# A change to a kernel

A Trainium2 kernel in Tile. Each change is traced through the code before it is run; then its result is given, and at the end why.

## The inputs

From the reference program:

~~~python
D_MODEL = 1024
BATCH = 1
SEQ = 512
DEPTH = 2
CHUNK = 64
N_META = 16
Q_BLOCK = 128
N_A = max(1, DEPTH // 2)
N_B = DEPTH - N_A
N_HEADS = 8
A_HEAD_DIM = D_MODEL // N_HEADS
A_KV_HEADS = 2
IDX_HEADS = 8
IDX_DIM = 64
TOPK_MAX = 256
A_Q = N_HEADS * A_HEAD_DIM
A_KV = A_KV_HEADS * A_HEAD_DIM
A_IDXQ = IDX_HEADS * IDX_DIM
A_SPLITS = [A_Q, A_Q + A_KV, A_Q + 2 * A_KV, A_Q + 2 * A_KV + A_IDXQ,
            A_Q + 2 * A_KV + A_IDXQ + IDX_DIM]
A_IN = A_Q + 2 * A_KV + A_IDXQ + IDX_DIM + IDX_HEADS
B_HEAD_DIM = D_MODEL // (2 * N_HEADS)
B_V_DIM = 2 * B_HEAD_DIM
B_Q = 2 * N_HEADS * B_HEAD_DIM
B_KV = 2 * N_HEADS * B_HEAD_DIM + N_HEADS * B_V_DIM
REL_BUCKETS = 32
REL_MAX_DIST = 128
D_FF = 2816
CONV_W = 3
EPS = 1e-6
NEG_INF = -1e30
FAR_CHUNK = 1 << 30
kernel_name = "yoco_dsa_diffattn_convffn_trunk"
_drawn_inputs = setup_inputs
def setup_inputs(seed: int = 0) -> dict:
    key = jax.random.key(seed)
    ks = jax.random.split(key, 26)
    f32 = jnp.float32
    def nrm(k, shape, scale):
        return jax.random.normal(k, shape, f32) * scale
    def gain(k, shape):
        return 1.0 + 0.05 * jax.random.normal(k, shape, f32)
    return {
        "x": nrm(ks[0], (BATCH, SEQ, D_MODEL), 1.0),
        "meta_tokens": nrm(ks[1], (N_META, D_MODEL), 1.0),
        "rel_table": nrm(ks[2], (REL_BUCKETS, N_HEADS), 0.5),
        "ln_attn_g": gain(ks[3], (DEPTH, D_MODEL)),
        "ln_ffn_g": gain(ks[4], (DEPTH, D_MODEL)),
        "w_in_a": nrm(ks[5], (N_A, D_MODEL, A_IN), D_MODEL ** -0.5),
        "w_o_a": nrm(ks[6], (N_A, A_Q, D_MODEL), A_Q ** -0.5),
        "qn_a": gain(ks[7], (N_A, A_HEAD_DIM)),
        "kn_a": gain(ks[8], (N_A, A_HEAD_DIM)),
        "kv_norm_g": gain(ks[9], (D_MODEL,)),
        "w_kv_b": nrm(ks[10], (D_MODEL, B_KV), D_MODEL ** -0.5),
        "kn_b": gain(ks[11], (B_HEAD_DIM,)),
        "w_q_b": nrm(ks[12], (N_B, D_MODEL, B_Q), D_MODEL ** -0.5),
        "qn_b": gain(ks[13], (N_B, B_HEAD_DIM)),
        "lam_q1": nrm(ks[14], (N_B, B_HEAD_DIM), 0.1),
        "lam_k1": nrm(ks[15], (N_B, B_HEAD_DIM), 0.1),
        "lam_q2": nrm(ks[16], (N_B, B_HEAD_DIM), 0.1),
        "lam_k2": nrm(ks[17], (N_B, B_HEAD_DIM), 0.1),
        "subln_b": gain(ks[18], (N_B, B_V_DIM)),
        "w_o_b": nrm(ks[19], (N_B, N_HEADS * B_V_DIM, D_MODEL), (N_HEADS * B_V_DIM) ** -0.5),
        "w_up": nrm(ks[20], (DEPTH, D_MODEL, 2 * D_FF), D_MODEL ** -0.5),
        "conv_w": nrm(ks[21], (DEPTH, CONV_W, 2 * D_FF), CONV_W ** -0.5),
        "conv_b": nrm(ks[22], (DEPTH, 2 * D_FF), 0.01),
        "w_down": nrm(ks[23], (DEPTH, D_FF, D_MODEL), D_FF ** -0.5),
    }
def setup_inputs(seed=0):
    import zlib
    import numpy as np
    out = dict(_drawn_inputs(seed))
    spreads = {}
    factors = {'qn_a': 4.619,
     'kn_a': 4.793,
     'lam_q1': 200.0,
     'conv_b': 4.514,
     'kn_b': 3.111,
     'qn_b': 3.179,
     'subln_b': 2.944}
    for name, (base, spread) in spreads.items():
        noise = np.random.default_rng([zlib.crc32(name.encode()), seed]).standard_normal(out[name].shape)
        drawn = base * np.exp(spread * noise) if base else spread * noise
        out[name] = __import__('jax').numpy.asarray(drawn.astype(out[name].dtype))
    for name, factor in factors.items():
        out[name] = (out[name] * factor).astype(out[name].dtype)
    return out
~~~

## The kernel

This version passes the check below. Parts that the changes do not touch are left out, as marked.

~~~python
import heapq
import math
import concourse.bass as bass
import concourse.tile as tile
from concourse import mybir
from concourse._compat import with_exitstack
from concourse.masks import make_identity
F32 = mybir.dt.float32
F32R = mybir.dt.float32r
AF = mybir.ActivationFunctionType
OP = mybir.AluOpType
PSUM = bass.MemoryType.PSUM
# ... lines 13 to 15 left out
T = 528
NM = 16
NB = 4
HN = (272, 256)
# ... lines 20 to 27 left out
C_G = 0
# ... lines 29 to 45 left out
    def tile(self, shape, dt, tag, name, bufs=None):
        return self.p.tile(shape, dt, tag=tag, name=name, bufs=self.b[tag])
class Weights:
    RAW = 3
    RING = {"w": 3, "s": 2}
    def __init__(self, nc, pool, par):
        self.nc, self.pool, self.par = nc, pool, par
        self.units, self.loads, self.raw, self.out = [], [], {}, {}
        self.loaded = self.scaled = self.ready = self.taken = self.freed = 0
        self.held = {"w": 0, "s": 0}
        self.sums, self.summed = {}, 0
        self.extra = None
    def add(self, src, n=8, m=128, g=None, lo="v", fold=None):
        self.units.append(("c", (len(self.loads),), n, m, lo))
        self.loads.append((src, n, m, g, fold))
    def add_pair(self, a, b):
        r = (len(self.loads), len(self.loads) + 1)
        for kind in ("G", "S12", "S34", "A22"):
            self.units.append((kind, r, 8, 128, "p" if kind == "A22" else "v"))
        for src in (a, b):
            self.loads.append((src, 8, 128, None, None))
    def load(self):
        src, n, m, g, fold = self.loads[self.loaded]
        raw = self.pool.tile([128, 8, 128], F32, tag="raw", name="raw", bufs=self.RAW)
        dst = raw[:, :n, :m]
        self.nc.sync.dma_start(dst if fold is None else dst.rearrange("p (a k) c -> p a k c", a=fold), src)
        self.raw[self.loaded] = raw
        self.loaded += 1
    def scale(self):
        src, n, m, g, fold = self.loads[self.scaled]
        if g is not None:
# ... lines 77 to 81 left out
    def add_up(self):
        kind, rs = self.units[self.summed][:2]
        if self.ring(kind) == "s":
            g, v = (self.raw[r] for r in rs)
            t = self.extra.tile([128, 8, 128], F32, tag="S", name="S", bufs=2)
            add = self.nc.gpsimd.tensor_tensor
            if kind == "S12":
                add(t[:, 0:4], v[:, 0:4], v[:, 4:8], op=OP.add)
                add(t[:, 4:8], t[:, 0:4], g[:, 0:4], op=OP.subtract)
                self.s2 = t[:, 4:8]
            else:
                add(t[:, 0:4], g[:, 0:4], v[:, 0:4], op=OP.subtract)
                add(t[:, 4:8], g[:, 4:8], self.s2, op=OP.subtract)
            self.sums[self.summed] = t
        self.summed += 1
    def can_add_up(self):
# ... lines 98 to 100 left out
        if self.ring(kind) == "s":
            return self.extra is not None and rs[-1] < self.scaled and len(self.sums) < 2
        return True
    def split(self):
        nc = self.nc
        kind, rs, n, m, lo = self.units[self.ready]
        ring = self.ring(kind)
        pool, tag = (self.pool, "") if ring == "w" else (self.extra, "s")
        if ring == "s":
            r = self.sums.pop(self.ready)
# ... lines 111 to 115 left out
        hi = pool.tile([128, 8, 128], F32R, tag=tag + "hi", name="hi", bufs=self.RING[ring])
        lt = pool.tile([128, 8, 128], F32R, tag=tag + "lo", name="lo", bufs=self.RING[ring])
        nc.scalar.copy(hi[:, :n, :m], r)
        eng = nc.vector if lo == "v" else nc.gpsimd
        eng.tensor_tensor(lt[:, :n, :m], r, hi[:, :n, :m].bitcast(F32), op=OP.subtract)
# ... lines 121 to 123 left out
        self.out[self.ready] = (hi, lt)
        self.held[ring] += 1
        self.ready += 1
    def can_split(self):
# ... lines 128 to 131 left out
        if ring == "s" and self.extra is None:
# ... lines 133 to 160 left out
class Trunk:
# ... lines 162 to 167 left out
    def pool(self, name, bufs=1, space=None):
        kw = {} if space is None else {"space": space}
        return self.tc.tile_pool(name=name, bufs=bufs, **kw)
    def pe(self, us):
        self.clock += us
        if self.bg is not None:
# ... lines 174 to 177 left out
    def poll(self):
        while self.later and self.later[0][0] <= self.clock:
            heapq.heappop(self.later)[2]()
        while self.bg is not None and self.credit > 0:
# ... lines 182 to 190 left out
    def fill(self, us):
        end = self.clock + us
        while self.filler is not None and self.clock < end:
            try:
                if next(self.filler) is False:
# ... lines 196 to 201 left out
    def drain(self):
        while self.filler is not None:
            c = self.clock
            self.fill(1e6)
            assert self.filler is None or self.clock > c, "filler is blocked"
    def run(self, gen):
        for _ in gen:
            self.poll()
    def mm(self, out, w, x, k, s, kw=0, kx=0, m=128, start=0, first=False, last=False):
        c0 = start if s == 0 else 0
# ... lines 212 to 215 left out
        for p, (wi, xi) in enumerate(((0, 0), (0, 1), (1, 0))):
# ... lines 217 to 219 left out
    def lin(self, x, evac, n=8, m=128, start=0, halves=(0, 1), w=None, kw=0, kx=0, done=True, tag="sp"):
        if w is None:
# ... lines 222 to 230 left out
    def halves(self, name):
        return tuple(self.ps.tile([128, 512], F32, tag="one", name=name) for _ in range(2))
# ... lines 233 to 237 left out
    def setup(self):
# ... lines 239 to 255 left out
        for s in (1, 0):
            c = slice(HO[s], HO[s] + HN[s])
# ... lines 258 to 283 left out
    def plan_weights(self):
        a, add = self.a, self.wt.add
        add(a["w_in"][16][:, :, 0:72], m=72)
        for j in range(4):
            add(a["w_in"][12 + j], lo="v" if j < 2 else "p")
        for j in range(8, 12):
            add(a["w_in"][j], lo="p")
        for j in range(8):
            add(a["w_in"][j], lo="p")
        wo = a["w_o_a"].rearrange("(a m) p k c -> a p m k c", m=2)
        for g in range(2):
            for j in range(4):
                add(wo[j][:, :, 4 * g:4 * g + 4, :], lo="p" if g == 0 else "v", fold=2)
        self.plan_ffn(0)
        for p in range(4):
            for src, j, g in self.project_order(p):
                add(a[src][j], g=C_G + 8 * g)
# ... lines 301 to 323 left out
    def table(self, func, after=None):
        src = self.warm[:, 0:1] if after is None else after
        self.nc.scalar.activation(self.warm[:src.shape[0], 1:2], src, func, scale=0.0)
    def lam(self, tmp):
        nc, par = self.nc, self.par
        lam = tmp.tile([128, 4], F32, name="lam")
        junk = tmp.tile([128, 64], F32, name="junk")
        for s in range(2):
            c = C_LAM + 128 * s
            nc.vector.tensor_tensor_reduce(out=junk, in0=par[:, c:c + 64], in1=par[:, c + 64:c + 128],
                                           scale=1.0, scalar=0.0, op0=OP.mult, op1=OP.add,
                                           accum_out=lam[:, s:s + 1])
        nc.scalar.activation(lam[:, 0:2], lam[:, 0:2], AF.Exp)
        nc.vector.tensor_sub(lam[:, 2:3], lam[:, 1:2], lam[:, 0:1])
        nc.vector.tensor_scalar(self.nlam, lam[:, 2:3], 1.0, -LAM_INIT, op0=OP.mult, op1=OP.add)
    HALF_REL = ((0, 512), (512, NREL))
    def bias_table(self, ps, tmp):
        nc = self.nc
        b = ps.tile([128, 1024], F32, tag="sp", name="btab")
        for (c0, c1), oh in zip(self.HALF_REL, self.oh):
            row = tmp.tile([8, T], F32, tag="q", name="brow", bufs=16)
            n = c1 - c0
            nc.tensor.matmul(b[:8, c0:c0 + n], self.tab, oh[:, :n], start=True, stop=True)
            nc.vector.tensor_scalar(row[:, :n], b[:8, c0:c0 + n], -1.0, None, op0=OP.mult)
            nc.gpsimd.dma_start(self.nbias[:, :, c0:c1], row[:, None, :n].to_broadcast([8, 128, n]))
        self.pe(2.2)
        big = tmp.tile([64, 64], F32, name="big")
        nc.gpsimd.memset(big, BIG)
        nc.gpsimd.dma_start(
            bass.AP(tensor=self.nbias.tensor, offset=self.nbias.offset + 127 + 464,
                    ap=[[NREL - 1, 64], [128 * NREL, 8], [1, 64]]), big[:, None, :].to_broadcast([64, 8, 64]))
        nc.gpsimd.dma_start(
            self.mbias, bass.AP(tensor=self.nbias.tensor, offset=self.nbias.offset + 127 + 400,
                                ap=[[NREL - 1, 16], [128 * NREL, 8], [1, 16]]))
    def bias(self, pool, i, h, bufs):
        if i < 0:
            return self.mbias[:, h, :]
        k = n_keys(i)
        t = pool.tile([128, T], F32, tag="nb", name="nb", bufs=bufs)
        self.nc.sync.dma_start(
            t[:, :k], bass.AP(tensor=self.nbias.tensor,
                              offset=self.nbias.offset + h * 128 * NREL + 127 + 528 - k,
                              ap=[[NREL - 1, 128], [1, k]]))
        return t[:, :k]
    def xtile(self, s):
        n = HN[s] + 8 * s
        full = tuple(self.X.tile([128, 8, n], F32R, tag=f"x{w}{s}", name=f"x{w}{s}") for w in "hl")
        return tuple(t[:, :, 8 * s:] for t in full) + full
    def add_h(self, m, ps, s, start=0, whole=False):
        c0 = start if s == 0 else HO[1]
        c1 = T if s == 1 or whole else HN[0]
        self.nc.vector.tensor_tensor(self.h[m][:, c0:c1], ps[:, 240 + c0:240 + c1], self.h[m][:, c0:c1], op=OP.add)
    def norm_sum(self, tmp, s, m, start=0):
        nc = self.nc
        c0, n = (start, HN[s] - start) if s == 0 else (HO[s], HN[s])
        acc = self.acc[s][:, :n]
        if m == 0:
            nc.scalar.activation(acc, self.h[m][:, c0:c0 + n], AF.Square)
        else:
# ... lines 383 to 389 stand in the diff
        w = n // nt
        def stats():
            st = ps.tile([128, 512], F32, tag="one", name="st")
            for c in range(nt):
                nc.tensor.matmul(st[:w, 2 * c:2 * c + 2], self.acc[s][:, c * w:(c + 1) * w], self.ones,
                                 start=True, stop=True)
            r = tmp.tile([128, 16], F32, tag="nr", name="nr", bufs=2)
            nc.scalar.activation(r[:w, 0:2 * nt], st[:w, 0:2 * nt], AF.Sqrt, bias=self.eps[:w], scale=1.0 / D)
            nc.vector.reciprocal(r[:w, 8:8 + 2 * nt], r[:w, 0:2 * nt])
            self.pe(0.214 * nt)
            self.defer(0.5 * gap, lambda: apply(r))
        def apply(r):
            R = ps.tile([128, 512], F32, tag="one", name="R")
            for c in range(nt):
                nc.tensor.transpose(R[:, c * w:(c + 1) * w], r[:w, 8 + 2 * c:9 + 2 * c].to_broadcast([w, 128]),
                                    self.ident[:w, :w])
            self.pe(0.107 * nt)
            dst[s] = self.xtile(s)
            xh, xl = dst[s][:2]
            o = c0 - HO[s]
            for m in range(KC):
                xf = tmp.tile([128, T], F32, tag=self.xx[0], name="nxf", bufs=self.xx[1])
                hm = self.h[m][:, c0:c0 + n]
                if g is None:
                    nc.vector.tensor_tensor(xf[:, :n], hm, R[:, :n], op=OP.mult)
# ... lines 415 to 422 stand in the diff
        st = self.ps.tile([128, 512], F32, tag="one", name="stk")
        rhs = self.ones if groups == 1 else self.ind
        for c in range(6):
            self.nc.tensor.matmul(st[:88, 2 * c:2 * c + 2], sq[:, 88 * c:88 * (c + 1)], rhs, start=True, stop=True)
        self.pe(6 * 0.214)
        return st
    def query_stats(self, sq, rhs, blocks=range(-1, NB)):
        st = self.ps.tile([128, 512], F32, tag="one", name="stq")
        for b in blocks:
            c0, n = q_cols(b)
            c = 2 * b if b >= 0 else 8
            self.nc.tensor.matmul(st[:n, c:c + 2], sq[:, c0:c0 + n], rhs, start=True, stop=True)
        self.pe(len(blocks) * 0.214)
        return st
    def replicate(self, tmp, r, groups):
        nc = self.nc
        R = self.ps.tile([128, 1024], F32, tag="sp", name="Rk")
        if groups > 1:
            w = 128 // groups
            ex = tmp.tile([128, 6, 128], F32, tag="ex", name="ex")
            nc.gpsimd.tensor_scalar(ex[:88].rearrange("p c (g w) -> p c g w", g=groups),
                                    r[:88, :, :, None].to_broadcast([88, 6, groups, w]), 1.0, 1.0,
                                    op0=OP.mult, op1=OP.mult)
        for c in range(6):
            src = r[:88, c, 0:1].to_broadcast([88, 128]) if groups == 1 else ex[:88, c, :]
            nc.tensor.transpose(R[:, 248 + 88 * c:336 + 88 * c], src, self.ident[:88, :88])
        self.pe(6 * 0.107)
        return R[:, 248:776]
    def values(self, vp, vf, tag, dst, bufs=1):
        nc = self.nc
        vt = self.ps.tile([128, 1024], F32, tag="sp", name="vt")
        for c in range(5):
            k0, n = key_chunk(c)
            nc.tensor.transpose(vt[:n, c * 128:(c + 1) * 128], vf[:, k0:k0 + n], self.ident)
        self.pe(5 * 0.107)
        vh = vp.tile([128, 5, 128], F32R, tag=tag + "h", name="vh", bufs=bufs)
        vl = vp.tile([128, 5, 128], F32R, tag=tag + "l", name="vl", bufs=bufs)
        for n, c0, c1 in ((128, 0, 4), (16, 4, 5)):
            v = vt[:n, 128 * c0:128 * c1].rearrange("p (c d) -> p c d", d=128)
            nc.scalar.copy(vh[:n, c0:c1], v)
            nc.vector.tensor_tensor(vl[:n, c0:c1], v, vh[:n, c0:c1].bitcast(F32), op=OP.subtract)
        dst.append((vh, vl))
    def mixer_a(self):
        nc, par = self.nc, self.par
        self.xx, self.tm = ("xx", 8), ("tm", 3)
        with self.pool("ap") as ap:
            A = {"ap": ap, "ps": self.ps, "x": [None, None]}
            self.start_a(A)
            self.index_a(A)
            self.attend_a(A)
    def start_a(self, A):
        nc, ap, ps, x = self.nc, A["ap"], A["ps"], A["x"]
# ... lines 475 to 478 left out
        for c0, c1 in self.HALF_REL:
            self.oh.append(ap.tile([32, T], F32, tag="q", name="oh", bufs=16))
            nc.scalar.dma_start(self.oh[-1][:, :c1 - c0], self.a["onehot"][:, c0:c1])
        for s in (1, 0):
            c0, n = HO[s], HN[s]
            sq = []
            for j in range(4):
                t = ap.tile([128, 2, 272], F32, tag="q", name="nsq", bufs=16)
                nc.scalar.activation(t[:, :, :n], self.hall[:, 2 * j:2 * j + 2, c0:c0 + n], AF.Square)
                sq.append(t)
# ... lines 489 to 491 left out
            self.norm(ap, s, x, C_G)
# ... lines 493 to 497 left out
        jobs.append((self.halves("linh"), wt.take(), 128, NM))
# ... lines 499 to 508 left out
        for b in (0, 64):
            nc.vector.tensor_tensor(klst[b:b + 64], kp[0:64, 240:768], kst[0:64].bitcast(F32), op=OP.subtract)
# ... lines 511 to 519 left out
        def evac(p):
            for e in range(2):
# ... lines 522 to 527 left out
                for u, o, n, c in parts:
                    src = u[a:a + 64, o:o + n]
                    nc.scalar.copy(t[a:a + 64, c:c + n], src)
                    nc.vector.tensor_tensor(t[b:b + 64, c:c + n], src, t[a:a + 64, c:c + n].bitcast(F32),
                                            op=OP.subtract)
                qi.append(t)
# ... lines 534 to 540 left out
    def index_a(self, A):
# ... lines 542 to 545 left out
        def kv():
            for j in range(2):
# ... lines 548 to 560 left out
                def apply(kg, r):
# ... lines 562 to 566 left out
                    nc.gpsimd.tensor_tensor(kl, kg, kh.bitcast(F32), op=OP.subtract)
                    A["k"].append((kh, kl))
# ... lines 569 to 578 left out
        for i in (3, 2, 1, 0):
            K = n_keys(i)
            W[i] = ap.tile([128, K], F32, name=f"W{i}")
            for h in range(8):
# ... lines 583 to 585 left out
                for k0, k1 in self.spans(K):
                    o = ps.tile([128, 512], F32, tag="one", name="is")[:, :k1 - k0]
# ... lines 588 to 634 left out
    def queries_a(self, A, g):
        nc, ap, ps = self.nc, A["ap"], A["ps"]
        rq = A["rq"][g] = ap.tile([128, 4, 40], F32, name=f"rq{g}")
        def evac(p, hh):
# ... lines 639 to 644 left out
            nc.vector.scalar_tensor_tensor(ql, src, self.gs[:, 0:1], qh.bitcast(F32), op0=OP.mult, op1=OP.subtract)
            A["q"].append((qh, ql))
            self.defer(1.5, lambda: stats(sq, hh))
        def stats(sq, hh):
# ... lines 649 to 651 left out
            if hh == 3:
                for n, c0, c1 in ((128, 0, 32), (16, 32, 40)):
                    v = rq[:n, :, c0:c1]
# ... lines 655 to 662 left out
    def attend_a(self, A):
# ... lines 664 to 681 left out
        def prep(j):
# ... lines 683 to 691 left out
            else:
                while A["M"][i] is None:
# ... lines 694 to 700 left out
        def score(j):
# ... lines 702 to 712 left out
            for k0, k1 in self.spans(K):
                s = ps.tile([128, 512], F32, tag="one", name="sa")[:nq, :k1 - k0]
                for p, (q, k) in enumerate(((qh, kh), (qh, kl), (ql, kh))):
# ... lines 716 to 733 left out
        def wo(g):
# ... lines 735 to 745 left out
            for a in range(3):
                if a:
                    w.append(self.wt.take())
# ... lines 749 to 755 left out
            w.append(self.wt.take())
# ... lines 757 to 763 left out
        self.after_h1 = lambda: self.norm(ap, 1, self.next_x, C_G + 8)
# ... lines 765 to 774 left out
        for u, (g, i) in enumerate(units):
# ... lines 776 to 787 left out
            for t in range(max(nch + 1, 5)):
# ... lines 789 to 794 left out
                if pend is not None:
                    ci, c, nk, ph, pl = pend
                    if pv is None:
                        pv = ps.tile([128, 512], F32, tag="one", name="pv")
                    for p, (v, pp) in enumerate(((vh, ph), (vh, pl), (vl, ph))):
                        nc.tensor.matmul(pv[:, :4 * nq], v[:nk, c, :], pp[:nk, :, :nq],
                                         start=(ci == 0 and p == 0), stop=(ci == nch - 1 and p == 2))
                    self.pe(3 * mm_cost(4 * nq))
                    pend = None
                if t < nch:
                    c = chunks[t]
                    k0, nk = key_chunk(c)
                    pt = ps.tile([128, 4, 128], F32, tag="one", name="pt")
                    for hh in range(4):
                        nc.tensor.transpose(pt[:nk, hh, :nq], P[4 * u + hh][0][:nq, k0:k0 + nk],
                                            self.ident[:nq, :nq])
                    self.pe(4 * 0.107)
                    ph = ap.tile([128, 4, 128], F32R, tag="ph", name="ph", bufs=2)
                    pl = ap.tile([128, 4, 128], F32R, tag="pl", name="pl", bufs=2)
                    nc.scalar.copy(ph[:nk, :, :nq], pt[:nk, :, :nq])
                    nc.vector.tensor_tensor(pl[:nk, :, :nq], pt[:nk, :, :nq], ph[:nk, :, :nq].bitcast(F32),
                                            op=OP.subtract)
                    pend = (t, c, nk, ph, pl)
                elif t == nch:
                    s = int(i >= 2)
                    d0 = c0 - HO[s]
                    src = pv[:, :4 * nq].rearrange("p (h q) -> p h q", q=nq)
                    oh, ol = (z[:, 0:4, d0:d0 + nq] for z in og[g][s])
                    nc.scalar.copy(oh, src)
                    nc.vector.tensor_tensor(ol, src, oh.bitcast(F32), op=OP.subtract)
                    finished.add((g, i))
                    if u == len(units) - 1:
                        j0 = 4 * u + 3
                        self.table(AF.Sqrt, P[j0][1][:, 2:3])
                self.fill(self.GAP_A)
            if g == 1 and i == 2:
                self.filler = self.chain(self.filler, wo(1))
        self.drain()
        self.flush()
    GAP_A = 0.85
    @staticmethod
    def chain(*gens):
        for g in gens:
            if g is not None:
                yield from g
    def ffn(self, l):
        nc, par, ps = self.nc, self.par, self.ps
        st0 = 0 if l == 0 else 12
        t0 = 0 if l == 0 else NM
        n = T - t0
        wt, x = self.wt, self.next_x
        cb = C_CONV + l * 176
        cnt = [0]
        self.xx, self.tm = ("ah", 8), ("c1", 2)
        mid = (st0 + T) // 2
        N = T - mid
        with self.pool("fp") as fp:
# ... lines 852 to 876 stand in the diff
            def product(w, wk, xs, xk, c0):
                out = ps.tile([128, 512], F32, tag="one", name="pr")[:, :N]
                for k in range(4):
                    for p, (wi, xi) in enumerate(((0, 0), (0, 1), (1, 0))):
                        nc.tensor.matmul(out, w[wi][:, wk + k, :], xs[xi][:, xk + k, c0:c0 + N],
                                         start=(k == 0 and p == 0), stop=(k == 3 and p == 2))
                    self.pe(3 * mm_cost(N))
                    self.poll()
                return out
            def up_pair(f):
                def small(name):
                    return fp.tile([128, 264], F32, tag="p", name=name, bufs=8)[:, :N]
                def add(out, p, q, eng=nc.vector):
                    eng.tensor_tensor(out, p, q, op=OP.add)
                x0, x1 = x[0][2:], x[1][2:]
                ug, uv = (fp.tile([128, T], F32, tag=t, name=t, bufs=1 + (t == "uv")) for t in ("ug", "uv"))
                G = wt.take()
                P1 = product(G, 0, x0, 0, st0)
                p1 = small("p1")
                nc.scalar.copy(p1, P1)
                P2 = product(G, 4, x0, 4, st0)
                wt.done()
                add(ug[:, st0:mid], P2, p1)
                S12 = wt.take()
                P5 = product(S12, 0, TT[0], 0, 0)
                p5 = small("p5")
                nc.scalar.copy(p5, P5)
                P6 = product(S12, 4, TT[1], 0, 0)
                wt.done("s")
                u2 = small("u2")
                add(u2, P6, p1)
                u4 = small("u4")
                add(u4, u2, p5, nc.gpsimd)
                S34 = wt.take()
                P7 = product(S34, 0, TT[2], 0, 0)
                u3 = small("u3")
                add(u3, P7, u2)
                add(uv[:, mid:T], u3, p5, nc.gpsimd)
                P3 = product(S34, 4, x1, 4, mid - 264)
                wt.done("s")
                add(ug[:, mid:T], P3, u4)
                evac(ug, f, 0, 0)
                A22 = wt.take()
                P4 = product(A22, 0, TT[3], 0, 0)
                wt.done()
                add(uv[:, st0:mid], P4, u3)
                evac(uv, f, 1, 0)
            def evac(u, f, e, off=240):
                j = f + NF * e
                w0, w1, w2, b = (par[:, cb + 44 * q + j:cb + 44 * q + j + 1] for q in range(4))
                t = fp.tile([128, T], F32, tag=f"c{e}", name=f"c{e}", bufs=2)
                nc.scalar.activation(t[:, :n], u[:, off + t0:off + T], AF.Identity, bias=b, scale=w2)
                for d, w in ((1, w1), (2, w0)):
                    z = d if l == 0 else 0
                    nc.vector.scalar_tensor_tensor(t[:, z:n], u[:, off + t0 + z - d:off + T - d], w, t[:, z:n],
                                                   op0=OP.mult, op1=OP.add)
                conv[e] = t
                if e == 1:
                    c = conv[0]
                    nc.scalar.activation(c[:, :n], c[:, :n], AF.Silu)
                    nc.vector.tensor_tensor(c[:, :n], c[:, :n], t[:, :n], op=OP.mult)
                    ah = fp.tile([128, T], F32R, tag="ah", name="ah", bufs=8)
                    al = fp.tile([128, T], F32R, tag="al", name="al", bufs=8)
# ... lines 940 to 951 stand in the diff
                    u = fp.tile([128, T], F32, tag="uv", name="u", bufs=2)
                    nc.scalar.copy(u[:, st0:272], out[0][:, st0:272])
                    nc.scalar.copy(u[:, 272:T], out[1][:, 0:256])
                    evac(u, j // 2, j % 2, 0)
                else:
                    evac(out, j // 2, j % 2)
                wt.done()
            def part(t, c0, c1, o):
                return t[c0 == 272][:, 0:c1 - c0] if isinstance(t, tuple) else t[:, o:o + c1 - c0]
            def block(t, w, f, k, cols, first, last):
                for p, (wi, ai) in enumerate(((0, 0), (0, 1), (1, 0))):
                    for c0, c1, o in cols:
                        nc.tensor.matmul(part(t, c0, c1, o), w[wi][:, k, :], acts[f][ai][:, c0:c1],
                                         start=(first and p == 0), stop=(last and p == 2))
                for c0, c1, o in cols:
                    self.pe(3 * mm_cost(c1 - c0))
                self.poll()
            cols = ((272, 528, 512), (0, 272, 240)) if l == 0 else ((0, 512, 0),)
            def add(t, m, cols, squares):
                for c0, c1, o in cols:
                    hv = self.h[m][:, t0 + c0:t0 + c1]
                    nc.vector.tensor_tensor(hv, part(t, c0, c1, o), hv, op=OP.add)
                    if squares:
                        self.norm_sum(fp, int(c0 == 272), m)
            def down(f0, f1):
                last = f1 == NF
                squares = last and l == 0
                nf = f1 - f0
                def new():
                    cnt[0] += 1
                    if cnt[0] % 2:
                        t = ps.tile([128, 1024], F32, tag="sp", name="dn")
                    elif l == 1:
                        t = ps.tile([128, 512], F32, tag="one", name="dn")
                    else:
                        t = self.halves("dn")
                    return t, wt.take()
                groups = [(0, 1), (2,), (3,), (4,), (5,), (6, 7)] if last else [(m,) for m in range(KC)]
                for grp in groups:
                    tw = [new() for _ in grp]
                    passes = [[c] for c in cols] if squares and grp == (6, 7) else [cols]
                    if grp == (6, 7) and l == 1:
                        for (t, w), m in zip(tw, grp):
                            for k in range(nf):
                                block(t, w, f0 + k, k, cols, k == 0, k == nf - 1)
                            finish(t, m)
                        continue
                    for ci, cc in enumerate(passes):
                        for k in range(nf):
                            for t, w in tw:
                                block(t, w, f0 + k, k, cc, k == 0, k == nf - 1)
                        for (t, w), m in zip(tw, grp):
                            add(t, m, cc, squares)
                            if l == 1 and last:
                                nc.sync.dma_start(self.out[m * 128:(m + 1) * 128, :], self.h[m][:, NM:T])
                            if ci == len(passes) - 1:
                                wt.done()
                        if squares and grp == (6, 7) and ci == 0:
                            self.norm(fp, 1, self.next_x)
            def finish(t, m):
                add(t, m, cols, False)
                nc.sync.dma_start(self.out[m * 128:(m + 1) * 128, :], self.h[m][:, NM:T])
                wt.done()
            if l == 0:
                self.next_x = [None, None]
            sums()
            for f in range(1, NF):
                if f >= self.PLAIN:
                    up_pair(f)
                for e in range(2 if f < self.PLAIN else 0):
                    if (f, e) != (1, 0):
                        self.run(self.lin(x, lambda u, f=f, e=e: evac(u, f, e), start=st0, tag="sp"))
                for f0, f1 in self.PARTS[:-1]:
                    if f == f1:
                        down(f0, f1)
            if l == 0:
                self.table(AF.Sqrt, conv[0][:, 0:1])
            down(*self.PARTS[-1])
            self.flush()
            wt.extra = None
    def mixer_b(self):
        self.xx, self.tm = ("xx", 4), ("tm", 2)
        with self.pool("bp") as bp:
            self.bp = bp
            self.norm(bp, 0, self.next_x)
            self.xb = self.next_x
            self.unit = -1
            self.att = [{"of": None} for _ in range(4)]
            self.run(self.project(0))
            self.lam(bp)
            self.filler = self.chain(self.project(1), self.project(2), self.project(3), self.wo_first())
            self.fill(self.LEAD_B)
            self.next_x = [None, None]
            self.attend_b()
            self.finish_out(3, (0,))
            self.drain()
            self.flush()
            self.split_out(3, (0,))
            self.run(self.wo_last(0))
            for _ in range(2):
                self.wt.done()
    def project(self, p):
        nc, bp, par, x, r = self.nc, self.bp, self.par, self.xb, self.att[p]
        kg, sqs, st = {}, {}, {}
        rq = r["rq"] = bp.tile([128, 4, 20], F32, tag="rq", name="rq", bufs=2)
        rk = bp.tile([128, 3, 24], F32, tag="rk", name="rk", bufs=1)
        def evac_k(src, m):
            src = src[:, 240:768]
            kg[m] = bp.tile([128, T], F32, tag="kg", name="kg", bufs=2)
            sq = bp.tile([128, T], F32, tag="sq", name="sq", bufs=2)
            nc.scalar.activation(sq, src, AF.Square)
            nc.scalar.mul(kg[m], src, par[:, C_KB:C_KB + 1])
            self.defer(1.5, lambda: stats_k(m, sq))
        def stats_k(m, sq):
            st = self.token_stats(sq, 2)
            nc.vector.tensor_copy(rk[:88, 0, 12 * m:12 * m + 12], st[:88, 0:12])
        def evac_q(src, m):
            src = src[:, 240:768]
            sq = bp.tile([128, T], F32, tag="sq", name="sq", bufs=2)
            for e in range(2):
                a, b = 64 * e, 64 - 64 * e
# ... lines 1073 to 1077 left out
                nc.vector.scalar_tensor_tensor(t[b:b + 64], src[a:a + 64], gs, t[a:a + 64].bitcast(F32),
                                               op0=OP.mult, op1=OP.subtract)
# ... lines 1080 to 1087 left out
        def roots():
            for n, c0, c1 in ((128, 0, 16), (16, 16, 20)):
                v = rq[:n, :, c0:c1]
                nc.scalar.activation(v[:, 0], v[:, 3], AF.Sqrt, bias=self.eps[:n], scale=1.0 / 64)
            nc.scalar.activation(rk[:88, 1], rk[:88, 0], AF.Sqrt, bias=self.eps[:88], scale=1.0 / 64)
            for n, c0, c1 in ((128, 0, 16), (16, 16, 20)):
                v = rq[:n, :, c0:c1]
# ... lines 1095 to 1101 left out
        def apply_k(m):
# ... lines 1103 to 1106 left out
            for e in range(2):
# ... lines 1108 to 1111 left out
                nc.vector.tensor_tensor(kl[a:a + 64], kg[m][a:a + 64], t[a:a + 64].bitcast(F32), op=OP.subtract)
# ... lines 1113 to 1120 left out
        if p == 0:
            w = [self.wt.take() for _ in range(2)]
            t = [self.ps.tile([128, 1024], F32, tag="sp", name="lin") for _ in range(2)]
# ... lines 1124 to 1145 left out
    def attend_b(self):
        nc, bp, ps = self.nc, self.bp, self.ps
        units = self.UNITS
        N = len(units)
        order = [(u, i, m) for u, (p, e, s) in enumerate(units) for job in self.JOBS[s] for i, ms in job for m in ms]
        pos = {k: j for j, k in enumerate(order)}
# ... lines 1152 to 1175 left out
        def scores(u, i, ms):
# ... lines 1177 to 1184 left out
            if both:
                tile_ = ps.tile([128, 512], F32, tag="one", name="sb")
            for m in ms:
# ... lines 1188 to 1199 left out
                for k0, k1 in self.spans(K):
                    if both:
                        o = tile_[:nq, K * m:K * (m + 1)]
# ... lines 1203 to 1212 left out
                dst = r["ss"][:nq, 0, c:c + 1] if m == 0 else sm[:nq, 5:6]
                nc.scalar.activation(xx[:nq, :K], xx[:nq, :K], AF.Exp, bias=sm[:nq, w + 1:w + 2], scale=-1.0,
                                     accum_out=dst)
                xs.append(xx)
# ... lines 1217 to 1227 left out
        def open_pair(p):
            r = self.att[p]
            for _ in range(1000):
# ... lines 1231 to 1234 left out
            r["of"] = bp.tile([128, 2, T], F32, tag="of", name="of", bufs=4)
        def stage(u):
            if u >= N:
# ... lines 1238 to 1245 left out
                done = [i for i, ms in job if 1 in ms]
                yield
                for i in todo:
                    combine(u, i)
                todo = done
            yield
            for i in todo:
                combine(u, i)
        G = self.GAP_B
        for _ in stage(0):
            self.fill(G)
        for u, (p, e, s) in enumerate(units):
            self.unit = u
            nxt = stage(u + 1)
            n = HN[s]
            vh, vl = self.att[p]["v"][e]
            pv = None
            pend = None
            chunks = self.CHUNKS[s]
            for t in range(len(chunks) + 1):
                next(nxt, None)
                self.fill(0.5 * G)
                if pend is not None:
                    c, ph, pl, q0 = pend
                    nk = key_chunk(c)[1]
                    if pv is None:
                        pv = ps.tile([128, 512], F32, tag="one", name="pv")
                    for z, (v, y) in enumerate(((vh, ph), (vh, pl), (vl, ph))):
                        nc.tensor.matmul(pv[:, q0:n], v[:nk, c, :], y[:nk, q0:n], start=(t == 1 and z == 0),
                                         stop=(t == len(chunks) and z == 2))
                    self.pe(3 * mm_cost(n - q0))
                if t < len(chunks):
                    c = chunks[t]
                    k0, nk = key_chunk(c)
                    pt = ps.tile([128, 512], F32, tag="one", name="pt")
                    q0 = n
                    for i in self.BLOCKS[s]:
                        if c < 4 and i < c:
                            continue
                        b0, nq = q_cols(i)
                        b0 -= HO[s]
                        q0 = min(q0, b0)
                        nc.tensor.transpose(pt[:nk, b0:b0 + nq], X[u, i][0][0][:nq, k0:k0 + nk], self.ident[:nq, :nq])
                        self.pe(0.107)
                    ph = bp.tile([128, 272], F32R, tag="ph", name="ph", bufs=2)
                    pl = bp.tile([128, 272], F32R, tag="pl", name="pl", bufs=2)
                    nc.scalar.copy(ph[:nk, q0:n], pt[:nk, q0:n])
                    nc.vector.tensor_tensor(pl[:nk, q0:n], pt[:nk, q0:n], ph[:nk, q0:n].bitcast(F32), op=OP.subtract)
                    pend = (c, ph, pl, q0)
                else:
                    nc.scalar.copy(self.att[p]["of"][:, e, HO[s]:HO[s] + n], pv[:, :n])
                self.fill(0.5 * G)
# ... lines 1298 to 1305 stand in the diff
    def finish_sums(self, p, halves=(1, 0)):
        nc, bp, r = self.nc, self.bp, self.att[p]
        of, ss = r["of"], r["ss"]
        blocks = [b for b in range(-1, NB) if (b >= 2) in halves]
        t0, t1 = (0 if 0 in halves else HO[1]), (T if 1 in halves else HO[1])
        i0, i1 = (0 if 0 in halves else 2), (NB if 1 in halves else 2)
        for e in range(2):
            sq = bp.tile([128, T], F32, tag="sq", name="sqo", bufs=2)
            nc.scalar.activation(sq[:, t0:t1], of[:, e, t0:t1], AF.Square)
            st = self.query_stats(sq, self.ones, blocks)
            nc.vector.tensor_copy(ss[:, 1, 2 * i0 + 2 + e:2 * i1 + 2:2], st[:, 2 * i0:2 * i1:2])
            if 0 in halves:
                nc.vector.tensor_copy(ss[:16, 1, e:e + 1], st[:16, 8:9])
        for n, c0, c1 in ((128, 2 * i0 + 2, 2 * i1 + 2), (16, 0, 2)):
            if n == 16 and 0 not in halves:
                continue
            v = ss[:n, :, c0:c1]
            nc.vector.scalar_tensor_tensor(v[:, 2], v[:, 0], EPS, v[:, 0], op0=OP.mult, op1=OP.mult)
            nc.vector.scalar_tensor_tensor(v[:, 2], v[:, 1], 1.0 / 128, v[:, 2], op0=OP.mult, op1=OP.add)
    def finish_roots(self, p, halves=(1, 0)):
        nc, r = self.nc, self.att[p]
        of, ss = r["of"], r["ss"]
        i0, i1 = (0 if 0 in halves else 2), (NB if 1 in halves else 2)
        for n, c0, c1 in ((128, 2 * i0 + 2, 2 * i1 + 2), (16, 0, 2)):
            if n == 16 and 0 not in halves:
                continue
            v = ss[:n, :, c0:c1]
            nc.scalar.activation(v[:, 3], v[:, 2], AF.Sqrt)
            nc.vector.reciprocal(v[:, 2], v[:, 3])
        def scale(e, s):
            R = self.ps.tile([128, 512], F32, tag="one", name="Ro")
            for i in self.BLOCKS[s]:
                c0, nq = q_cols(i)
                c0 -= HO[s]
                c = 2 * i + 2 + e
                nc.tensor.transpose(R[:, c0:c0 + nq], ss[:nq, 2, c:c + 1].to_broadcast([nq, 128]),
                                    self.ident[:nq, :nq])
                self.pe(0.107)
            v = of[:, e, HO[s]:HO[s] + HN[s]]
            nc.vector.scalar_tensor_tensor(v, v, self.gs[:, 2:3], R[:, :HN[s]], op0=OP.mult, op1=OP.mult)
            r["done"] = r.get("done", 0) + 1
        for j, (s, e) in enumerate((s, e) for s in halves for e in range(2)):
            self.defer(1.5 + 0.7 * j, lambda e=e, s=s: scale(e, s))
    def split_out(self, p, halves=(1, 0)):
        nc = self.nc
        for s in halves:
            dst = self.y[s][0][:, 2 * p:2 * p + 2, :]
            src = self.att[p]["of"][:, :, HO[s]:HO[s] + HN[s]]
            nc.scalar.copy(dst, src)
            nc.gpsimd.tensor_tensor(self.y[s][1][:, 2 * p:2 * p + 2, :], src, dst.bitcast(F32), op=OP.subtract)
    def wait_out(self, p, n):
        while self.att[p].get("done", 0) < n:
            self.pe(0.2)
            yield
    def wo_first(self):
# ... lines 1361 to 1379 left out
        self.ws = [self.wt.take() for _ in range(2)]
        yield from self.wo_last(1)
        self.norm(self.bp, 1, self.next_x, C_G + 32)
# ... lines 1383 to 1444 left out
~~~

## The check

Each version is built for the chip and then run in the instruction-level simulator with its race detector on. The run must end, and the outputs must be finite and agree with the reference within bounds. A version can fail by a data race, a semaphore race, a deadlock, NaN or inf, wrong values, a read of memory that it has not written, or a refusal by the build. The simulator fills memory that was never written with NaN and refuses most reads of bytes that still belong to an earlier tile. Tile gives a tile its slot at its first write; tiles of one tag take their slots in the order in which the code first writes them, while other ready work may be reordered; a deadlock over slots is found when the kernel is built.

## Change 1, to the kernel above

~~~diff
--- before.py
+++ after.py
@@ -383,7 +383,7 @@
             sq = tmp.tile([128, T], F32, tag=self.tm[0], name="nsq", bufs=self.tm[1])
             nc.scalar.activation(sq[:, :n], self.h[m][:, c0:c0 + n], AF.Square)
             nc.vector.tensor_tensor(acc, acc, sq[:, :n], op=OP.add)
-    def norm(self, tmp, s, dst, g=None, start=0, gap=1.0):
+    def norm(self, tmp, s, dst, g=None, start=0, gap=1.0, keep=None):
         nc, ps = self.nc, self.ps
         c0, n = (start, HN[s] - start) if s == 0 else (HO[s], HN[s])
         nt = 2 if s == 1 else 4
@@ -415,8 +415,10 @@
                 else:
                     nc.vector.scalar_tensor_tensor(xf[:, :n], hm, self.par[:, g + m:g + m + 1], R[:, :n],
                                                    op0=OP.mult, op1=OP.mult)
+                if keep is not None:
+                    keep.append(xf)
                 nc.scalar.copy(xh[:, m, o:o + n], xf[:, :n])
-                eng = nc.vector if m % 3 == 0 else nc.gpsimd
+                eng = nc.vector if m % 2 == 0 else nc.gpsimd
                 eng.tensor_tensor(xl[:, m, o:o + n], xf[:, :n], xh[:, m, o:o + n].bitcast(F32), op=OP.subtract)
         self.defer(gap, stats)
     def token_stats(self, sq, groups):
@@ -852,25 +854,32 @@
             acts, conv = {}, {}
             wt.extra = fp
             TT = [tuple(fp.tile([128, 4, 264], F32R, name=f"T{w}{j}") for w in "hl") for j in range(4)]
+            B, xf = {}, []
+            def pair_tile(name):
+                return fp.tile([128, T], F32, tag="al", name=name, bufs=8)[:, :2 * N].rearrange("p (k c) -> p k c", k=2)
+            def join(c0, c1, o0):
+                for g in range(2):
+                    for r in range(2):
+                        if (g, r) not in B:
+                            B[g, r] = pair_tile("b")
+                        k = slice(4 * r + 2 * g, 4 * r + 2 * g + 2)
+                        hi, lo = (x[1][2 + z][:, k, c0:c1].bitcast(F32) for z in range(2))
+                        nc.gpsimd.tensor_tensor(B[g, r][:, :, o0:o0 + c1 - c0], hi, lo, op=OP.add)
             def sums():
                 for z in range(2):
                     nc.scalar.copy(x[1][2 + z][:, :, 0:8], x[0][2 + z][:, :, 264:272])
-                def tile_(tag):
-                    return fp.tile([128, T], F32, tag=tag, name="b", bufs=8)[:, :2 * N].rearrange(
-                        "p (k c) -> p k c", k=2)
+                join(mid - 264, 8, 0)
+                def sub(out, p, q):
+                    nc.vector.tensor_tensor(out, p, q, op=OP.subtract)
                 for g in range(2):
-                    b = {}
-                    for r in range(2):
-                        for c in range(2):
-                            k = slice(4 * r + 2 * g, 4 * r + 2 * g + 2)
-                            hi, lo = ((x[0][2 + z][:, k, st0:mid] if c == 0 else x[1][2 + z][:, k, mid - 264:264])
-                                      for z in range(2))
-                            t = b[r, c] = tile_("ah")
-                            (nc.vector if c else nc.gpsimd).tensor_tensor(t, hi.bitcast(F32), lo.bitcast(F32), op=OP.add)
-                    t = [tile_("al") for _ in range(4)]
-                    terms = ((b[0, 1], b[0, 0]), (b[1, 1], t[0]), (b[1, 1], b[0, 1]), (b[1, 0], t[1]))
-                    for j, (p, q) in enumerate(terms):
-                        nc.vector.tensor_tensor(t[j], p, q, op=OP.subtract)
+                    t = [pair_tile("t") for _ in range(4)]
+                    for kk in range(2):
+                        sub(t[0][:, kk], B[g, 0][:, kk], xf[2 * g + kk][:, :N])
+                    sub(t[1], B[g, 1], t[0])
+                    for kk in range(2):
+                        sub(t[3][:, kk], xf[4 + 2 * g + kk][:, :N], t[1][:, kk])
+                    sub(t[2], B[g, 1], B[g, 0])
+                    for j in range(4):
                         hi, lo = (TT[j][z][:, 2 * g:2 * g + 2, :N] for z in range(2))
                         nc.scalar.copy(hi, t[j])
                         nc.vector.tensor_tensor(lo, t[j], hi.bitcast(F32), op=OP.subtract)
@@ -940,12 +949,13 @@
                     nc.scalar.copy(ah[:, :n], c[:, :n])
                     nc.vector.tensor_tensor(al[:, :n], c[:, :n], ah[:, :n].bitcast(F32), op=OP.subtract)
                     acts[f] = (ah, al)
-            self.norm(fp, 0, x, C_G + 8 * (1 if l == 0 else 4), st0)
+            self.norm(fp, 0, x, C_G + 8 * (1 if l == 0 else 4), st0, keep=xf)
             first = [(ps.tile([128, 1024], F32, tag="sp", name="lin"), wt.take(), 128, st0) for _ in range(2)]
             first.append((self.halves("linh"), wt.take(), 128, st0))
             wt.pump()
             self.run(self.lin_many(x, first, 1))
             self.flush()
+            join(8, 264, 272 - mid)
             self.run(self.lin_many(x, first, 0))
             for j, (out, *_) in enumerate(first):
                 if isinstance(out, tuple):
@@ -1298,8 +1308,8 @@
             for _ in nxt:
                 self.fill(0.5 * G)
         self.unit = N
-    GAP_B = 1.5
-    LEAD_B = 7.0
+    GAP_B = 1.3
+    LEAD_B = 10.0
     def finish_out(self, p, halves=(1, 0)):
         self.finish_sums(p, halves)
         self.finish_roots(p, halves)
~~~

### Trace

1. Hunks in diff order.
   - `norm` gains `keep=None`.
   - Inside `apply`, each `xf` (tag `self.xx[0]`) is appended to `keep`, and the `xl` subtraction alternates engines by `m % 2` instead of `m % 3`.
   - In `ffn`, `B` and `xf` are added. `pair_tile` takes tag `al`, bufs 8. `join` writes `B[g, r]` on gpsimd from `x[1]`.
   - `sums` is rewritten: it reads `B` and the kept `xf` tiles and writes `t` in tag `al`. The old `b` tiles in tag `ah` disappear.
   - The `norm` call passes `keep=xf`, and `join(8, 264, 272 - mid)` is placed between the two `lin_many` runs.
   - `GAP_B` goes from 1.5 to 1.3 and `LEAD_B` from 7.0 to 10.0.

2. Engine choice in `norm`. Both inputs of `eng.tensor_tensor(xl..., xf..., xh..., op=OP.subtract)` are SBUF tiles, so gpsimd is legal: the Trainium skill's PSUM page forbids gpsimd only PSUM operands. Now m = 0, 2, 4, 6 run on vector and m = 1, 3, 5, 7 on gpsimd. Each `xl[:, m]` is still written once. This closes.

3. Column arithmetic.
   - l = 0: `st0` = 0, `mid` = 264, `N` = 264. `join(8, 264, 8)` fills B columns 8..264, and `join(0, 8, 0)` fills 0..8.
   - l = 1: `st0` = 12, `mid` = 270, `N` = 258. `join(8, 264, 2)` fills 2..258, and `join(6, 8, 0)` fills 0..2.
   - B is therefore covered completely in both layers. `pair_tile` needs 2·N = 528 or 516 of T = 528 columns, which fits.
   - The kept `xf` has n = 272 − `st0` = 272 or 260 columns, starting at `st0`. The read `[:, :N]` takes `st0` up to `mid` in both cases: 0..264 and 12..270.
   - These are the columns that `x[0][2 + z][:, k, st0:mid]` supplied before.

4. Is the algebra kept? The old terms were t0 = b01 − b00, t1 = b11 − t0, t2 = b11 − b01 and t3 = b10 − t1.
   - The new lines give `t[0]` = B[g,0] − xf[2g+kk], `t[1]` = B[g,1] − t[0], `t[3]` = xf[4+2g+kk] − t[1] and `t[2]` = B[g,1] − B[g,0].
   - With `k = slice(4 * r + 2 * g, ...)`, B[g, r] is the former b[r, 1], and `xf[4 * r + 2 * g + kk]` is the former b[r, 0] up to the rounding of hi + lo.
   - The values agree.

5. Are the operands written in time, in code order?
   - `xf` is appended in `apply`, which is deferred. `self.flush()` stands before `join(8, ...)`, and `sums()` comes much later.
   - Columns 8..264 of `x[1]` are the norm's own columns. Columns 0..8 are written by the `nc.scalar.copy` at the head of `sums`, which precedes `join(mid - 264, 8, 0)`.
   - The later join finds `(g, r)` already in `B` and reuses the tile. No unwritten bytes are read.

6. Slots of tag `ah`. In `ffn`, `self.xx` is `("ah", 8)`, so `norm(fp, 0, ...)` writes its `xf` tiles into tag `ah` with 8 slots. The indices in `sums` reach `xf[7]`, and `apply` loops m over the chunks of `hall`, giving eight tiles, m = 0..7.
   - Before the change the last accessors of each `xf` were the `xh` copy and the `xl` subtraction, so the slots came free inside `norm`.
   - Now each has one more accessor: `xf[2 * g + kk]` in the sub to `t[0]`, or `xf[4 + 2 * g + kk]` in the sub to `t[3]`.
   - A tile's release depends on all its accessors, so all eight `ah` slots stay held until those subs run. The first released can only be `xf[0]` or `xf[1]`, through g = 0's `t[0]`.

7. Who asks for a ninth `ah` slot before that? After the two `lin_many` runs the loop over `first` (three entries) calls `evac(out, j // 2, j % 2)`.
   - j = 0 is (f 0, e 0) and j = 1 is (f 0, e 1).
   - For e == 1, `evac` makes `ah = fp.tile(..., tag="ah", bufs=8)` and `al = fp.tile(..., tag="al", bufs=8)`, and issues `nc.scalar.copy(ah[:, :n], c[:, :n])` followed by `nc.vector.tensor_tensor(al[:, :n], c[:, :n], ah[:, :n].bitcast(F32), op=OP.subtract)`.
   - This loop precedes the call `sums()` in the code. The copy is the ninth first write in tag `ah` and must wait for an `xf` release.

8. Can the subs of `sums` overtake that copy, since other ready work may be reordered? Their destinations have to be considered.
   - First writes in tag `al`, in code order: B[0,0], B[0,1], B[1,0], B[1,1] (slots 1 to 4, from `join(8, ...)`), then `al` of f = 0 (fifth), then g = 0's `t[0]` (sixth), `t[1]`, `t[3]`, `t[2]`.
   - Tiles of one tag are first written in code order, so `t[0]` cannot take its slot until `al` of f = 0 has been written.
   - `al` of f = 0 reads `ah` of f = 0.
   - The chain is: `ah`(0) waits for a slot held by some `xf`; the earliest release of an `xf` waits for `sub(t[0][:, kk], B[g, 0][:, kk], xf[...])`; that write, sixth in tag `al`, waits for `al`(0), fifth; and `al`(0) waits for `ah`(0). The cycle is closed.

9. Could a slot in `ah` be free after all?
   - Bufs is 8 on both the `norm` tile and the `evac` tile, and eight `xf` tiles are live. Within `fp`, nothing else in that tag precedes them.
   - The `xf[4..7]` tiles are released even later, behind `t[3]`, which depends on `t[1]` and `t[0]`.
   - Free slots in `al` (three after `al`(0)) do not help, because the order within the tag binds.
   - In layer 0 this is met at the first `evac` with e == 1. Layer 1 would repeat it.

10. Would the rest of `sums` hold by itself?
   - `t[2]` of g = 0 is the ninth tile of `al`, and B[0,0] and B[0,1] are still needed by that very sub.
   - `t[0]` can be released once `t[1]` and the two TT[0] copies are done, none of which needs `t[2]`. No second cycle is certain there.

11. `GAP_B` and `LEAD_B` only feed `self.fill`, altering how filler work is interleaved. The loops they pace are partly left out, so nothing is concluded about them.

12. Weighing. The arithmetic, the columns and the order of writes hold. The fault is the lifetime of the kept tiles: eight `xf` tiles fill all eight `ah` slots until `sums`, while `evac` of f = 0 needs one earlier and tag `al` orders its output before the `t` tiles that would free them. The cycle exists on every schedule that keeps the tag order, so the forecast is a slot deadlock found when the kernel is built.

Verdict before the run: it deadlocks (chance of passing: 4 in 100).

### Result

The version deadlocked.

~~~text
DeadlockException: Deadlock detected!
Tile ah_3650 (needed by I-3652, InstTensorCopy from kernel.py::949) is waiting for a slot of tag 'ah' (without tag= or offset=, a tile's tag is its name) of pool 'fp' (bufs=8); all of that tag's slots are held by nxf_3477, nxf_3481, nxf_3485, nxf_3489, nxf_3493, nxf_3497, nxf_3501, nxf_3505.
Tile hi_3851 (needed by I-3853, InstTensorCopy from kernel.py::118) is waiting for a slot of tag 'shi' of pool 'fp' (bufs=2); all of that tag's slots are held by hi_3658, hi_3662.
Tile hi_3924 (needed by I-3926, InstTensorCopy from kernel.py::118) is waiting for a slot of tag 'hi' (without tag= or offset=, a tile's tag is its name) of pool 'weights' (bufs=3); all of that tag's slots are held by hi_3681, hi_3788, hi_3900.
Tile raw_4039 (needed by I-4040, InstDMACopy from kernel.py::71) is waiting for a slot of tag 'raw' (without tag= or offset=, a tile's tag is its name) of pool 'weights' (bufs=3); all of that tag's slots are held by raw_3685, raw_3892, raw_3904.
Tile S_3894 (needed by I-3895, InstTensorTensor from kernel.py::89) is waiting for a slot of tag 'S' (without tag= or offset=, a tile's tag is its name) of pool 'fp' (bufs=2); all of that tag's slots are held by S_3668, S_3671.
If the tiles on a line above must be live at the same time, raise bufs= for their tag or give some of them another tag.
  line 1451, in kernel: with tile.TileContext(nc) as tc:
~~~

## Trying a fix

Steps 6 to 8 found it: `ah_3650`, needed by I-3652, is the copy in `evac`; `nxf_3477` to `nxf_3505` are the eight kept `xf` tiles in tag `ah`. A repair must place their last reads, in `sums()`, before that `evac`; more slots would cost space.

~~~diff
--- before.py
+++ after.py
@@ -958,4 +958,5 @@
             join(8, 264, 272 - mid)
             self.run(self.lin_many(x, first, 0))
+            sums()
             for j, (out, *_) in enumerate(first):
                 if isinstance(out, tuple):
@@ -1025,5 +1026,4 @@
             if l == 0:
                 self.next_x = [None, None]
-            sums()
             for f in range(1, NF):
                 if f >= self.PLAIN:
~~~

Tag `al` now takes four `B` and four `t` tiles without waiting for `al` of f = 0. The second four `t` tiles wait only on work that reads the first group, so all `xf` slots come free before `evac`. No space is added and `sums` takes no PSUM. The operands are complete after `self.flush()`. The left risk is a second fault hidden behind this one, such as the new `GAP_B` and `LEAD_B` pacing. Chance of passing: 86 in 100.

The patched version passed the check.

The run confirms that the cycle is gone and no second fault stopped it; the patched version was not run on a chip. The patch cures the fault and keeps the change's hunks. It gives up the freedom of `al` of f = 0 to be written before the `t` tiles. "The operands are complete after `self.flush()`" is false: `sums` itself writes `x[1]`'s columns 0 to 8. "A repair must place their last reads" before that `evac` is too strong: a ninth `ah` slot, space permitting, is another mend.

## Why change 1 failed

The deciding rule is the check's: tiles of one tag are first written in code order, so free `al` slots cannot let a later tile pass an earlier one. Before the change, `xf` was last read inside `norm`, and the `b` tiles of `sums` came after `ah` of f = 0, which protected the same `evac` lines. The `shi`, `hi`, `raw` and `S` waits are likely consequences.

On a chip. The build stops while the instructions are being ordered, so no program exists and nothing reaches a chip.

The trace in hindsight. The forecast was right. Step 8 decided it, and the slot orders in steps 6 to 9 agree when recounted.

One slip, without effect: step 10 says "the two TT[0] copies", but there is one `nc.scalar.copy(hi, t[j])` and one `OP.subtract` into `lo`.

Step 6 took eight tiles without the printed value of `KC`; the message settles it. Step 11's open doubt is settled for the simulator: the patched version keeps `GAP_B = 1.3` and `LEAD_B = 10.0`. Step 9's repeat in layer 1 was not seen: the message reports one `ah` wait.

To carry over. When a change keeps tiles of a rotating tag alive for a later reader, count that tag's slots up to the reader in code order, and follow every tag the reader's output shares with the code that requests the next slot.
